# Moving some weight-residual subtractions to GpSimd, reordering the value-centring matmuls, and re-placing and spreading the retention-gate work among the big slots

A Trainium2 kernel in Tile, reviewed for correctness before it was run.

## The reference

~~~python
import jax, jax.numpy as jnp
from jax import lax
import numpy as np
D_MODEL = 1024
BATCH = 1
SEQ = 256
DEPTH = 2
N_META = 16
BLOCK = 128
WINDOW = 128
RET_HEADS = 8
RET_QK_DIM = D_MODEL // 16
RET_V_DIM = D_MODEL // 8
ATT_Q_HEADS = 8
ATT_KV_HEADS = 2
ATT_GROUP = ATT_Q_HEADS // ATT_KV_HEADS
ATT_HEAD_DIM = D_MODEL // 16
ROPE_DIM = ATT_HEAD_DIM // 4
ROPE_THETA = 500000.0
XPOS_THETA = 10000.0
D_FF = 4 * D_MODEL
EPS = 1e-6
NEG_INF = -1e30
RET_QK = RET_HEADS * RET_QK_DIM
RET_V = RET_HEADS * RET_V_DIM
ATT_Q = ATT_Q_HEADS * ATT_HEAD_DIM
ATT_KV = ATT_KV_HEADS * ATT_HEAD_DIM
SPLITS = (RET_QK, RET_QK, RET_V, RET_V, ATT_Q, ATT_KV, ATT_KV, D_MODEL, D_MODEL)
D_IN = sum(SPLITS)
kernel_name = "hybrid_retention_swa_gated_encoder"
def rms_norm(x, g):
    xf = x.astype(jnp.float32)
    y = xf * lax.rsqrt(jnp.mean(xf * xf, axis=-1, keepdims=True) + EPS)
    return (y * g.astype(jnp.float32)).astype(x.dtype)
def rotate(x, pos, theta, rot_dim):
    half = rot_dim // 2
    freqs = jnp.power(jnp.float32(theta), -jnp.arange(0, rot_dim, 2, dtype=jnp.float32) / rot_dim)
    ang = pos.astype(jnp.float32)[:, None] * freqs[None, :]
    cos = jnp.cos(ang)[:, None, :]
    sin = jnp.sin(ang)[:, None, :]
    xf = x.astype(jnp.float32)
    x1, x2 = xf[..., :half], xf[..., half:rot_dim]
    out = jnp.concatenate([x1 * cos - x2 * sin, x2 * cos + x1 * sin, xf[..., rot_dim:]], axis=-1)
    return out.astype(x.dtype)
def retention_dir(q, k, v, log_gamma, include_diag):
    C = q.shape[-2]
    idx = jnp.arange(C, dtype=jnp.float32)
    rel = idx[:, None] - idx[None, :]
    lg = log_gamma[:, None, None]
    mask = (rel >= 0) if include_diag else (rel > 0)
    decay_in = jnp.where(mask[None], jnp.exp(lg * jnp.maximum(rel, 0.0)[None]), 0.0)
    s = jnp.einsum('bhncd,bhnkd->bhnck', q, k) * decay_in[:, None]
    o_in = jnp.einsum('bhnck,bhnke->bhnce', s, v)
    k_dec = k * jnp.exp(lg * (C - 1 - idx)[None, :])[:, None, :, :].transpose(0, 1, 3, 2)
    kv = jnp.einsum('bhncd,bhnce->bhnde', k_dec, v)
    chunk_decay = jnp.exp(log_gamma * C)[:, None, None]
    def step(state, kv_n):
        return state * chunk_decay + kv_n, state
    init = jnp.zeros(kv.shape[:2] + kv.shape[3:], jnp.float32)
    _, s_prev = lax.scan(step, init, jnp.moveaxis(kv, 2, 0))
    s_prev = jnp.moveaxis(s_prev, 0, 2)
    q_dec = q * jnp.exp(lg * (idx + 1.0)[None, :])[:, None, :, :].transpose(0, 1, 3, 2)
    o_x = jnp.einsum('bhncd,bhnde->bhnce', q_dec, s_prev)
    return o_in + o_x
def retention_branch(q, k, v, gate, log_decay, pad):
    B, L = q.shape[:2]
    Lp = L + pad
    nc = Lp // BLOCK
    pos = jnp.arange(L)
    q = rotate(q, pos, XPOS_THETA, RET_QK_DIM) * (RET_QK_DIM ** -0.5)
    k = rotate(k, pos, XPOS_THETA, RET_QK_DIM)
    def chunk(t):
        t = jnp.pad(t.astype(jnp.float32), ((0, 0), (pad, 0), (0, 0), (0, 0)))
        return t.reshape(B, nc, BLOCK, t.shape[2], t.shape[3]).transpose(0, 3, 1, 2, 4)
    qc, kc, vc = chunk(q), chunk(k), chunk(v)
    flip = lambda t: t[:, :, ::-1, ::-1]
    o = retention_dir(qc, kc, vc, log_decay[0], True) + flip(
        retention_dir(flip(qc), flip(kc), flip(vc), log_decay[1], False))
    o = o.transpose(0, 2, 3, 1, 4).reshape(B, Lp, RET_HEADS, RET_V_DIM)[:, pad:]
    mu = jnp.mean(o, axis=-1, keepdims=True)
    var = jnp.mean(jnp.square(o - mu), axis=-1, keepdims=True)
    o = (o - mu) * lax.rsqrt(var + EPS)
    o = o.reshape(B, L, RET_V).astype(gate.dtype)
    return o * jax.nn.silu(gate)
def attention_branch(q, k, v, sink, pad):
    B, L = q.shape[:2]
    Lp = L + pad
    nb = Lp // BLOCK
    pos = jnp.arange(L)
    q = rotate(q, pos, ROPE_THETA, ROPE_DIM)
    k = rotate(k, pos, ROPE_THETA, ROPE_DIM)
    meta_k, meta_v = k[:, :N_META], v[:, :N_META]
    qb = jnp.pad(q, ((0, 0), (pad, 0), (0, 0), (0, 0))).reshape(
        B, nb, BLOCK, ATT_KV_HEADS, ATT_GROUP, ATT_HEAD_DIM)
    ext = ((0, 0), (pad + BLOCK, BLOCK), (0, 0), (0, 0))
    kb = jnp.pad(k, ext).reshape(B, nb + 2, BLOCK, ATT_KV_HEADS, ATT_HEAD_DIM)
    vb = jnp.pad(v, ext).reshape(B, nb + 2, BLOCK, ATT_KV_HEADS, ATT_HEAD_DIM)
    def band(t):
        return jnp.concatenate([t[:, :-2], t[:, 1:-1], t[:, 2:]], axis=2)
    kband, vband = band(kb), band(vb)
    qpos = jnp.arange(nb)[:, None] * BLOCK + jnp.arange(BLOCK)[None, :]
    kpos = (jnp.arange(nb)[:, None] - 1) * BLOCK + jnp.arange(3 * BLOCK)[None, :]
    valid = ((kpos[:, None, :] >= pad + N_META) & (kpos[:, None, :] < Lp)
             & (jnp.abs(qpos[:, :, None] - kpos[:, None, :]) <= WINDOW))
    scale = ATT_HEAD_DIM ** -0.5
    s_band = jnp.einsum('bnqgrd,bnkgd->bngrqk', qb, kband).astype(jnp.float32) * scale
    s_band = jnp.where(valid[None, :, None, None], s_band, NEG_INF)
    s_meta = jnp.einsum('bnqgrd,bmgd->bngrqm', qb, meta_k).astype(jnp.float32) * scale
    s_sink = jnp.broadcast_to(sink.astype(jnp.float32).reshape(1, 1, ATT_KV_HEADS, ATT_GROUP, 1, 1),
                              s_meta.shape[:-1] + (1,))
    p = jax.nn.softmax(jnp.concatenate([s_sink, s_meta, s_band], axis=-1), axis=-1).astype(v.dtype)
    o = (jnp.einsum('bngrqm,bmgd->bnqgrd', p[..., 1:1 + N_META], meta_v)
         + jnp.einsum('bngrqk,bnkgd->bnqgrd', p[..., 1 + N_META:], vband))
    return o.reshape(B, Lp, ATT_Q)[:, pad:]
def setup_inputs(seed: int = 0) -> dict:
    key = jax.random.key(seed)
    ks = jax.random.split(key, 14)
    f = jnp.float32
    nrm = lambda k, shape, s: jax.random.normal(k, shape, f) * s
    heads = np.arange(RET_HEADS)
    base = np.log(-np.log(1.0 - 2.0 ** (-5.0 - heads))).astype(np.float32)
    return {
        "x": nrm(ks[0], (BATCH, SEQ, D_MODEL), 1.0),
        "meta_tokens": nrm(ks[1], (N_META, D_MODEL), 1.0),
        "w_in": nrm(ks[2], (DEPTH, D_MODEL, D_IN), D_MODEL ** -0.5),
        "w_ret_o": nrm(ks[3], (DEPTH, RET_V, D_MODEL), RET_V ** -0.5),
        "w_att_o": nrm(ks[4], (DEPTH, ATT_Q, D_MODEL), ATT_Q ** -0.5),
        "w_mix_o": nrm(ks[5], (DEPTH, D_MODEL, D_MODEL), D_MODEL ** -0.5),
        "w_ff1": nrm(ks[6], (DEPTH, D_MODEL, D_FF), D_MODEL ** -0.5),
        "w_ff2": nrm(ks[7], (DEPTH, D_FF, D_MODEL), D_FF ** -0.5),
        "norm_mix_pre": 1.0 + nrm(ks[8], (DEPTH, D_MODEL), 0.02),
        "norm_mix_post": 1.0 + nrm(ks[9], (DEPTH, D_MODEL), 0.02),
        "norm_ff_pre": 1.0 + nrm(ks[10], (DEPTH, D_MODEL), 0.02),
        "norm_ff_post": 1.0 + nrm(ks[11], (DEPTH, D_MODEL), 0.02),
        "ret_decay": jnp.asarray(base)[None, None, :] + nrm(ks[12], (DEPTH, 2, RET_HEADS), 0.05),
        "attn_sink": nrm(ks[13], (DEPTH, ATT_Q_HEADS), 0.5),
    }
def reference(x, meta_tokens, w_in, w_ret_o, w_att_o, w_mix_o, w_ff1, w_ff2,
              norm_mix_pre, norm_mix_post, norm_ff_pre, norm_ff_post, ret_decay, attn_sink):
    B = x.shape[0]
    h = jnp.concatenate([jnp.broadcast_to(meta_tokens[None].astype(x.dtype), (B, N_META, D_MODEL)), x], axis=1)
    L = h.shape[1]
    pad = (-L) % BLOCK
    for l in range(DEPTH):
        u = rms_norm(h, norm_mix_pre[l])
        proj = u @ w_in[l]
        parts, off = [], 0
        for size in SPLITS:
            parts.append(proj[..., off:off + size])
            off += size
        q_r, k_r, v_r, g_r, q_a, k_a, v_a, gate_r, gate_a = parts
        log_decay = -jnp.exp(ret_decay[l].astype(jnp.float32))
        y_r = retention_branch(q_r.reshape(B, L, RET_HEADS, RET_QK_DIM),
                               k_r.reshape(B, L, RET_HEADS, RET_QK_DIM),
                               v_r.reshape(B, L, RET_HEADS, RET_V_DIM),
                               g_r, log_decay, pad) @ w_ret_o[l]
        y_a = attention_branch(q_a.reshape(B, L, ATT_Q_HEADS, ATT_HEAD_DIM),
                               k_a.reshape(B, L, ATT_KV_HEADS, ATT_HEAD_DIM),
                               v_a.reshape(B, L, ATT_KV_HEADS, ATT_HEAD_DIM),
                               attn_sink[l], pad) @ w_att_o[l]
        mix = (jax.nn.sigmoid(gate_r) * y_r + jax.nn.sigmoid(gate_a) * y_a) @ w_mix_o[l]
        h = h + rms_norm(mix, norm_mix_post[l])
        u = rms_norm(h, norm_ff_pre[l])
        ff = jnp.square(jax.nn.relu(u @ w_ff1[l])) @ w_ff2[l]
        h = h + rms_norm(ff, norm_ff_post[l])
    return h[:, N_META:]
_drawn_inputs = setup_inputs
def setup_inputs(seed=0):
    import zlib
    import numpy as np
    out = dict(_drawn_inputs(seed))
    spreads = {}
    factors = {'norm_ff_pre': 2.819, 'norm_ff_post': 3.083, 'attn_sink': 8.0, 'norm_mix_post': 2.899}
    for name, (base, spread) in spreads.items():
        noise = np.random.default_rng([zlib.crc32(name.encode()), seed]).standard_normal(out[name].shape)
        drawn = base * np.exp(spread * noise) if base else spread * noise
        out[name] = __import__('jax').numpy.asarray(drawn.astype(out[name].dtype))
    for name, factor in factors.items():
        out[name] = (out[name] * factor).astype(out[name].dtype)
    return out
~~~

## The kernel before

This version passed the check below.

Parts that the change does not touch are left out, as marked.

~~~python
from contextlib import ExitStack
import numpy as np
import concourse.bass as bass
import concourse.tile as tile
from concourse import mybir
from concourse._compat import with_exitstack
F32 = mybir.dt.float32
F32R = mybir.dt.float32r
F16 = mybir.dt.float16
BF16 = mybir.dt.bfloat16
AF = mybir.ActivationFunctionType
ALU = mybir.AluOpType
PSUM = bass.MemoryType.PSUM
P = 128
D = 1024
KD = D // P
SEQ = 256
NM = 16
T = SEQ + NM
DEPTH = 2
WIN = 128
FF = 4 * D
KF = FF // P
UNITS = 46 + 4 + 8 + 8 + 32 + 32
TW = 400
ROW = 320
LAG = 4
F = [8, 9, 6, 6, 2, 7, 2, 5, 4]
BEHIND = 4
SUM = 8
LAG0 = 4
WARM = 10
MATS = ["eye", "cen", "o1024", "o128", "blk"]
@with_exitstack
def encoder(ctx: ExitStack, tc: tile.TileContext, order, w, h_in, gains, dec, decm, sink, sinkm, tabs, mats, esel, masks, rel, relm, grow, out):
    nc = tc.nc
    V, A, PE, G = nc.vector, nc.scalar, nc.tensor, nc.gpsimd
    mul, add, sub, mn = ALU.mult, ALU.add, ALU.subtract, ALU.min
    def pool(name, bufs=1, **kw):
        return ctx.enter_context(tc.tile_pool(name=name, bufs=bufs, **kw))
    const = pool("const")
    big = pool("big")
    ring = pool("ring", 4)
    one = pool("one")
    two = pool("two", 2)
    four = pool("four", 4)
    psum = pool("psum", space=PSUM)
    BANKS = {"a": 3, "s": 2, "t": 2, "o": 1}
    turn = [0]
    ring.tile([P, 48], F32, name="gap", bufs=1)
    def slot(i, name, shape=(KD, T), dt=F32):
        return big.tile([P] + list(shape), dt, tag=f"b{i}", name=name)
    def rows(t):
        return [t[:, k] for k in range(t.shape[1])]
    def half(i, name):
        return rows(slot(i, name, (4, T)))
    def tokens(i, name, shape=(KD,), at=32):
        return slot(i, name, (*shape, ROW), F32R)[..., at:at + T]
    def bank(tag, shape=None):
        t = psum.tile([P, 512], F32, tag=tag, name="ps_" + tag, bufs=BANKS[tag])
# ... lines 61 to 72 left out
    def f(t):
        return t.bitcast(F32)
    def stt(o, a, s, b, op0=mul, op1=mul):
        V.scalar_tensor_tensor(out=o, in0=a, scalar=s, in1=b, op0=op0, op1=op1)
    def split(xh, xl, x):
        A.activation(xh, x, AF.Copy)
        V.tensor_tensor(out=xl, in0=x, in1=f(xh), op=sub)
    def load(ap, dt=F32, name=None):
        t = const.tile(list(ap.shape), dt, name=name)
        nc.sync.dma_start(t, ap)
        return t
    count = {"load": 0}
    raws = []
    held = {}
    def fetch(parts=1):
        i = count["load"]
        count["load"] += 1
        raw = ring.tile([P, D], F32, tag="raw", name="raw", bufs=3)
        n = D // parts
        cuts = [slice(j * n, (j + 1) * n) for j in range(parts)]
        raws.append((raw, cuts))
        for c in cuts:
            nc.sync.dma_start(raw[:, c], w[i][:, c])
            yield
    def unit(*name):
        i = len(order)
        order.append(name)
        if not raws:
            list(fetch())
        raw, cuts = raws.pop(0)
        wh = ring.tile([P, D], F32R, tag="wh", name="wh")
        wl = ring.tile([P, D], F32R, tag="wl", name="wl")
        for c in cuts:
            with ExitStack() as later:
                for ins in held.get(i, ()):
                    later.enter_context(tc.issue_after(ins))
                A.activation(wh[:, c], raw[:, c], AF.Copy)
                V.tensor_tensor(out=wl[:, c], in0=raw[:, c], in1=f(wh[:, c]), op=sub)
        return wh, wl
    def mm3(ps, ah, al, bh, bl, first=True, last=True):
        PE.matmul(ps, ah, bh, start=first, stop=False)
        PE.matmul(ps, ah, bl, start=False, stop=False)
        return PE.matmul(ps, al, bh, start=False, stop=last)
    deferred = []
    def flush():
        while deferred:
            deferred.pop(0)()
    def product(x, c0, tag, *name):
        wh, wl = unit(*name)
        ps = bank(tag, [T])
        for k in range(KD):
            sl = slice(k * P, (k + 1) * P)
            ins = mm3(ps[:, c0:], wh[:, sl], wl[:, sl], x[0][:, k, c0:], x[1][:, k, c0:], k == 0, k == KD - 1)
            if k == LAG and deferred:
                with tc.issue_after(ins.ins):
                    flush()
            yield ins, ps
    def proj(x, c0, tag, *name):
        for _, ps in product(x, c0, tag, *name):
            pass
        return ps
    def newton(y1, x, e, y, w2):
        sq = A.activation(w2, y, AF.Square)
        if e:
            stt(w2, x, e, w2, op0=add)
        else:
            V.tensor_tensor(out=w2, in0=x, in1=w2, op=mul)
        if y1 is not None:
            stt(y1, w2, 3.0, y, op0=sub)
        return sq
    idle = const.tile([P, P], F32, name="idle")
    V.memset(idle, 0.0)
    def warm(n):
        ps = bank("t", [P])
        for _ in range(n):
            tc.keep_in_program_order(PE.matmul(ps, idle, idle, start=True, stop=True))
    def mean(parts, c0):
        ms = bank("o", [T])
        for i, p in enumerate(parts):
            PE.matmul(ms[:, c0:], mat["o1024"], p[:, c0:], start=i == 0, stop=i == len(parts) - 1)
        return ms
    def rsqrt(y1, ms, c0):
        y = two.tile([P, T], F32, tag="t1", name="y")
        w2 = two.tile([P, T], F32, tag="t2", name="w2")
        A.activation(y[:, c0:], ms[:, c0:], AF.Ln)
        A.activation(y[:, c0:], y[:, c0:], AF.Exp, scale=-0.5)
        return y, w2, newton(None if y1 is None else y1[:, c0:], ms[:, c0:], 0.0, y[:, c0:], w2[:, c0:])
    warm(WARM)
    h = const.tile([P, KD, T], F32, name="h")
    g = const.tile([P, DEPTH, 4, KD], F32, name="g")
    heads = [slot(5 + i, "leads", (2, D)) for i in range(2)]
    leads = [heads[j // 2][:, j % 2] for j in range(4)]
    def lead_in(queue, j, c):
# ... lines 166 to 180 left out
    eps = const.tile([P, 1], F32, name="eps")
    V.memset(eps, 1e-6)
    def square(src, c0):
        sq = two.tile([P, T], F32, tag="sq", name="sq", bufs=3)
        A.activation(sq[:, c0:], src, AF.Square)
        return sq
    def enter(l, n, c0, update):
        x = [tokens(i, "u" + "hl"[i], at=16 * l) for i in range(2)]
        ss = one.tile([P, T], F32, tag="ss", name="ss")
        lag = KD if n else LAG0
        def accumulate(k):
            sq = square(h[:, k, c0:], c0)
            if k == 0:
                V.tensor_scalar(out=ss[:, c0:], in0=sq[:, c0:], scalar1=8e-6, scalar2=None, op0=add)
            else:
                V.tensor_tensor(out=ss[:, c0:], in0=ss[:, c0:], in1=sq[:, c0:], op=add)
        for k in range(KD):
            if update:
                update(k)
            gk = g[:, l, n, k:k + 1]
            A.activation(x[0][:, k, c0:], h[:, k, c0:], AF.Copy, scale=gk)
            stt(x[1][:, k, c0:], h[:, k, c0:], gk, f(x[0][:, k, c0:]), op1=sub)
            if k >= lag:
                accumulate(k - lag)
        if update and n == 0:
            for k in range(KD - lag, KD):
                accumulate(k)
        return x, ss, accumulate
    def lead():
        x = [tokens(i, "u" + "hl"[i], at=0) for i in range(2)]
        s8 = slot(7, "s8")
        ss = one.tile([P, T], F32, tag="ss", name="ss")
        ps = [bank("asas"[m], [T]) for m in range(4)]
        behind = {}
        def put(e, method, *args, **kw):
            if e in behind:
                with tc.issue_after(behind[e]):
                    ins = method(*args, **kw)
            else:
                ins = method(*args, **kw)
            behind[e] = ins.ins
        def squares(j):
            put("A", A.activation, s8[:, 2 * j:2 * j + 2], h[:, 2 * j:2 * j + 2], AF.Square)
        def add_squares(j):
            put("V", V.scalar_tensor_tensor, out=s8[:, 0:2], in0=s8[:, 0:2], scalar=4e-6 if j == 1 else 0.0, in1=s8[:, 2 * j:2 * j + 2], op0=add, op1=add)
        for k in range(KD):
            j, c = k // 2, slice(k % 2 * 512, k % 2 * 512 + 512)
            if k % 2 == 0:
                order.append(("lead", j))
                wh = ring.tile([P, D], F32R, tag="wh", name="wh")
                wl = ring.tile([P, D], F32R, tag="wl", name="wl")
# ... lines 232 to 248 left out
    def leave(l, n, c0, products, init=None):
        yg = slot(4, "yg")
        ss = one.tile([P, T], F32, tag="ss", name="ss2")
        for m, ps in products:
            sq = square(ps[:, c0:], c0)
            A.activation(yg[:, m, c0:], ps[:, c0:], AF.Copy, scale=g[:, l, n, m:m + 1])
            if m == 0 and init is None:
                V.tensor_scalar(out=ss[:, c0:], in0=sq[:, c0:], scalar1=8e-6, scalar2=None, op0=add)
            elif m < KD - 1:
                V.tensor_tensor(out=ss[:, c0:], in0=(init if m == 0 else ss)[:, c0:], in1=sq[:, c0:], op=add)
        y1 = one.tile([P, T], F32, tag="rb", name="y1")
        ms = mean([ss, sq], c0)
# ... lines 261 to 263 left out
        def update(k):
            yk = yg[:, k, c0:]
            if k == 0:
                V.tensor_tensor(out=yk, in0=yk, in1=y[:, c0:], op=mul)
                stt(yk, w2[:, c0:], 3.0, yk, op0=sub)
                stt(h[:, k, c0:], yk, -0.5, h[:, k, c0:], op1=add)
                stt(y1[:, c0:], w2[:, c0:], 3.0, y[:, c0:], op0=sub)
            else:
                stt(yk, yk, -0.5, y1[:, c0:])
                V.tensor_tensor(out=h[:, k, c0:], in0=h[:, k, c0:], in1=yk, op=add)
        return update
    mat = {}
    def zeros(shape, name, dt=F32):
        t = const.tile(shape, dt, name=name)
        nc.gpsimd.memset(f(t) if dt == F32R else t, 0.0)
        return t
    kblk = [zeros([P, 4, 4, 32], f"kblk{i}", F32R) for i in range(3)]
# ... lines 281 to 286 left out
    def late_constants():
# ... lines 288 to 299 left out
        skn = const.tile(list(sk.shape), F32, name="skn")
        skmn = const.tile(list(skm.shape), F32, name="skmn")
# ... lines 302 to 306 left out
    for l in range(DEPTH):
        c0 = 16 * l
        if l == 0:
            u, ss, early = lead()
        else:
            u, ss, _ = enter(l, 0, 0, update)
            early = [proj(u, 0, "asas"[i], "v_r", i) for i in range(4)]
        if l == 0:
            mat_sb = load(mats, name="mats")
            mat.update((n, mat_sb[:, i]) for i, n in enumerate(MATS))
        tab = one.tile([P, 4, T], F32, tag="tab", name="tab")
        nc.sync.dma_start(tab, tabs)
        rb = one.tile([P, T], F32, tag="rb", name="rb")
# ... lines 320 to 324 left out
        if l == 0:
            ready[5] = one.tile([P, T], F32, tag="vat", name="vt5")
            V.scalar_tensor_tensor(out=ready[5], in0=proj(u, 0, "t", "v_r", 5), scalar=-0.5, in1=rb, op0=mul, op1=mul)
        def rotated(ps, base, perm, cc):
            sl = slice(cc, T)
            t1 = two.tile([P, T], F32, tag="t1", name="t1")
            t2 = two.tile([P, T], F32, tag="t2", name="t2")
            V.tensor_tensor(out=t1[:, sl], in0=ps[:, sl], in1=tab[:, base + 1, sl], op=mul)
            V.stream_shuffle(t2[:, sl], t1[:, sl], perm)
            V.tensor_tensor(out=t1[:, sl], in0=ps[:, sl], in1=tab[:, base, sl], op=mul)
            V.tensor_tensor(out=t2[:, sl], in0=t1[:, sl], in1=t2[:, sl], op=add)
            return t2
        pads = slot("10a", "pads", (768,))
        vtm = pads[:, 0:512].rearrange("p (a c k) -> p a c k", a=4, c=4)
        va = [pads[:, 512 + P * c:512 + P * (c + 1)].rearrange("p (a b) -> p a b", a=2) for c in range(2)]
        V.memset(pads, 0.0)
        vr = slot(2, "vr", (2, D))
        vm = one.tile([P, 8, P], F32R, tag="vm", name="vm")
        if l == 0:
            cst = late_constants()
            m0 = slot(7, "m0", (2176,))
            qblk, pm, pmblk, pmt, ka0 = (m0[:, a:b] for a, b in ((0, 512), (512, 784), (784, 1296), (1296, 1552), (1552, 1824)))
            G.memset(qblk, 0.0)
        es_sb, mask, rel_sb, relm_sb, skn, skmn, de, dem = cst
        ka = [one.tile([P, T], F32R, tag=f"ka{i}", name="ka") for i in range(2)]
        halves = slice(0, 64), slice(64, 128)
        qa = slot(8, "qa", (2, 4, T), F32R)
        vat = one.tile([P, T], F32, tag="vat", name="vat")
        tpv = {}
        scaled = []
        def value_r(hh):
            q, m = hh // 4, hh % 4
            if m == 0:
                tpv[q] = bank("s", [4, P]), [bank("t") for _ in range(2)]
            tpm, tps = tpv[q]
            vt = ready.get(hh)
            if vt is None:
                vt = two.tile([P, T], F32, tag="t1", name="vt")
                last = V.scalar_tensor_tensor(out=vt, in0=early.pop(0) if early else proj(u, 0, "a", "v_r", hh), scalar=-0.5, in1=rb, op0=mul, op1=mul)
                scaled.append(last.ins)
            mine = vtm[:, m]
            G.tensor_copy(mine[:, :, 16 * (m % 2):16 * (m % 2) + 16], fourfold(vt[:, 0:16]))
            def centre():
                PE.matmul(tpm[:, m], mine, mat["cen"], start=True, stop=True)
                for c in range(2):
                    PE.matmul(tps[c][:, m * P:(m + 1) * P], vt[:, 16 + c * P:16 + (c + 1) * P], mat["cen"], start=True, stop=True)
                if m == 3:
                    for c in range(2):
                        A.activation(vr[:, c, q * 512:(q + 1) * 512], tps[c], AF.Copy)
                    A.activation(vm[:, 4 * q:4 * q + 4], tpm, AF.Copy)
                    for r in odds:
                        low = vm[r, 4 * q:4 * q + 4]
                        V.tensor_tensor(out=low, in0=tpm[r], in1=f(low), op=sub)
            deferred.append(centre)
            if early:
                flush()
        def key_a():
            r = rotated(proj(u, 0, "a", "k_a", 0), 2, XOR8, 0)
            for a in range(2):
                for b in range(2):
                    A.activation(ka[a][halves[b]], r[halves[a]], AF.Copy)
            for a in range(2):
                V.tensor_tensor(out=kal[halves[a], a], in0=r[halves[a]], in1=f(ka[a][halves[a]]), op=sub)
            if l == 0:
                V.tensor_copy(ka0, r)
        def query_a(t):
            r = rotated(proj(u, c0, "a", "q_a", t), 2, XOR8, c0)
            for a in range(2):
                hi, lo = halves[a], halves[1 - a]
                A.activation(qa[hi, a, t, c0:], r[hi, c0:], AF.Copy, scale=-0.125)
                stt(qa[lo, a, t, c0:], r[hi, c0:], -0.125, f(qa[hi, a, t, c0:]), op1=sub)
            if l == 0:
                for gg in range(2):
                    rows = slice(64 * gg, 64 * gg + 64)
                    o = P * t + 32 * t + 16 * gg
                    G.tensor_scalar(out=qblk[rows, o:o + 16], in0=r[rows, 0:16], scalar1=-0.125, scalar2=None, op0=mul)
        for hh in range(5):
            value_r(hh)
        with tc.issue_after(scaled[-1]):
            for i in (2, 3):
                stt(tab[:, i], tab[:, i], -0.5, rb)
        key_a()
        for i in range(3):
            value_r(5 + i)
            query_a(i)
        stt(vat, proj(u, 0, "a", "v_a", 0), -0.5, rb)
        query_a(3)
        with tc.issue_after(scaled[-1]):
            for i in range(2):
                stt(tab[:, i], tab[:, i], -0.5, rb)
        vmp = one.tile([P, P], F32R, tag="vmp", name="vmp")
        for gg in range(2):
            G.tensor_copy(vblk[64 * gg:64 * gg + 64, :, 16 * gg:16 * gg + 16], fourfold(vat[64 * gg:64 * gg + 64, 0:16]))
        tp = bank("t")
        for c in range(2):
            PE.transpose(tp[:, c * P:(c + 1) * P], vat[:, 16 + c * P:16 + (c + 1) * P], mat["eye"])
        PE.transpose(tp[:, 256:384], vblk, mat["eye"])
        for c in range(2):
            V.tensor_copy(va[c], tp[:, c * P:(c + 1) * P].rearrange("p (a b) -> p a b", a=2))
        V.tensor_copy(vmp, tp[:, 256:384])
        for r in odds:
            V.tensor_tensor(out=vmp[r], in0=tp[r, 256:384], in1=f(vmp[r]), op=sub)
        qk = [slot(3 + i, "qk", (2, 4, T), F32R) if i == 0 else slot(9, "qkl", (2, 4, T), F32R) for i in range(2)]
        ao = tokens(5, "ao", (2, 4), 32 - c0)
        ql = slot("10b", "ql", (4, T), F32R), ql1
        nc.gpsimd.memset(f(ql[0][halves[1]]), 0.0)
        gt = slot(4, "gt")
        thr = slot(6, "thr")
        gate = {"g_r": rows(gt), "gate_r": rows(thr)}
        queue = []
        for t in range(4):
            queue += [("q_r", t), ("g_r", 2 * t), ("k_r", t), ("g_r", 2 * t + 1)]
        queue += [(n, m) for n in ("gate_r", "gate_a") for m in range(KD)]
        current = []
        anchor = [None]
        def finish(name, i, ps):
            if name in gate:
                if i == len(gate[name]):
                    gate[name] += half("10b", "tha")
                stt(gate[name][i][:, c0:], ps[:, c0:], -0.5, rb[:, c0:])
            else:
                j, cc = (0, c0) if name == "q_r" else (1, 0)
                r = rotated(ps, 0, XOR16, cc)
                for a in range(2):
# ... lines 449 to 451 left out
                    if j:
                        V.tensor_tensor(out=qk[1][lo, a, i, cc:], in0=r[hi, cc:], in1=f(x), op=sub)
                        G.tensor_copy(kblk[a][:, i, :, 16 * a:16 * a + 16], fourfold(f(qk[1][:, a, i, 0:16])))
                        G.tensor_copy(kblk[2][hi, i, :, 16 * a:16 * a + 16], fourfold(f(x[:, 0:16])))
                    else:
                        A.activation(qk[0][lo, a, i, cc:], r[hi, cc:], AF.Copy)
                        V.tensor_tensor(out=ql[a][hi, i, cc:], in0=r[hi, cc:], in1=f(x), op=sub)
        def fill(n):
            for _ in range(n):
                if not current:
                    if not queue:
                        return
                    name, i = queue.pop(0)
                    cc = 0 if name == "k_r" else c0
                    current.append((name, i, product(u, cc, "a", name, i), [0]))
                name, i, gen, done = current[0]
                ins, ps = next(gen)
                anchor[0] = ins.ins
                done[0] += 1
                if done[0] == KD:
                    list(gen)
                    current.pop()
                    finish(name, i, ps)
        def behind():
            return tc.issue_after(anchor[0])
        def softmax(ps, mk, sn, rs):
            m1 = four.tile([P, 1], F32, tag="m1", name="m1")
            sm = four.tile([P, 1], F32, tag="sm", name="sm")
            ex = two.tile([P, T + 1], F32, tag="tt", name="ex")
            A.activation(ps[:, T:T + 1], sn, AF.Copy)
            V.tensor_tensor_reduce(out=ps[:, :T], in0=ps[:, :T], in1=mk, scale=1.0, scalar=sn, op0=add, op1=mn, accum_out=m1)
            A.activation(ex, ps[:, :T + 1], AF.Exp, scale=-1.0, bias=m1, accum_out=sm)
            V.reciprocal(rs, sm)
            return ex
        fill(F[8])
        if l == 0:
            ps = bank("s")
            for t in range(4):
                PE.matmul(ps[:, :T], qblk[:, t * P:(t + 1) * P], ka0, start=t == 0, stop=t == 3)
            rs = four.tile([P, 1], F32, tag="rs", name="rs")
            ex = softmax(ps, mask[:, 2], skmn[:, l:l + 1], rs)
            V.tensor_scalar(out=pm, in0=ex[:, :T], scalar1=rs, scalar2=None, op0=mul)
            for c in range(4):
                V.tensor_tensor(
                    out=pmblk.rearrange("p (t c g k) -> p t c g k", t=4, c=4, g=2)[:, :, c],
                    in0=mat["blk"].rearrange("p (t g k) -> p t g k", t=4, g=2),
                    in1=pm[:, 0:16].unsqueeze(1).unsqueeze(1).to_broadcast([P, 4, 2, 16]),
                    op=mul,
                )
            tp = bank("t", [2, P])
            for c in range(2):
                PE.transpose(tp[:, c], pm[:, 16 + c * P:16 + (c + 1) * P], mat["eye"])
            V.tensor_copy(pmt.rearrange("p (a b) -> p a b", a=2), tp)
        pmk, pns, pts = {}, {}, {}
        def score(hh):
            t, gg = hh // 2, hh % 2
            if gg == 0:
                pmk[t] = two.tile([P, 2, 4, 32], F32, tag="pmk", name="pmk")
            pns[hh] = []
            for it in range(2):
                ps = bank("s")
                sl = slice(16 + it * P, 16 + (it + 1) * P)
                PE.matmul(ps[:, :T], qa[:, gg, t, sl], ka[gg], start=True, stop=False)
                PE.matmul(ps[:, :T], qa[:, gg, t, sl], kal[:, gg], start=False, stop=True)
                rs = four.tile([P, 1], F32, tag="rs", name="rs")
                ex = softmax(ps, mask[:, it], skn[:, l, hh:hh + 1], rs)
                G.tensor_scalar(out=pmk[t][:, it, :, 16 * gg:16 * gg + 16], in0=fourfold(ex[:, 0:16]), scalar1=rs, scalar2=None, op0=mul)
                pn = four.tile([P, SEQ], F32, tag="sd", name="pn")
                A.activation(pn, ex[:, 16:T], AF.Copy, scale=rs)
                pns[hh].append(pn)
        def turned(hh):
            tp = bank("t", [2, 2, P])
            for it in range(2):
                for c in range(2):
                    PE.transpose(tp[:, c, it], pns[hh][it][:, c * P:(c + 1) * P], mat["eye"])
            pt = four.tile([P, 2, T], F32, tag="pt", name="pt", bufs=3)
            A.activation(pt[:, :, 16:].rearrange("p c (i q) -> p c i q", i=2), tp, AF.Copy)
# ... lines 529 to 531 left out
            if hh % 2:
                t = hh // 2
                tp = bank("t", [T])
                for it in range(2):
                    PE.transpose(tp[:, 16 + it * P:16 + (it + 1) * P], pmk[t][:, it], mat["eye"])
                if l == 0:
                    PE.matmul(tp[:, 0:16], pmblk[:, P * t:P * t + P], es_sb, start=True, stop=True)
                ptm = two.tile([P, T], F32R, tag="tb", name="ptm")
                A.activation(ptm[:, c0:], tp[:, c0:], AF.Copy)
                V.tensor_tensor(out=ptm[lows, c0:], in0=tp[lows, c0:], in1=f(ptm[lows, c0:]), op=sub)
                pmk[t] = ptm
        def attended(t):
            po = bank("o", [T])
            for c in range(2):
                for gg in range(2):
                    PE.matmul(po[halves[gg], c0:], va[c][:, gg], pts[2 * t + gg][:, c, c0:], start=c == 0, stop=False)
            PE.matmul(po[:, c0:], vmp, pmk[t][:, c0:], start=False, stop=True)
            A.activation(ao[:, 0, t, c0:], po[:, c0:], AF.Copy)
            V.tensor_tensor(out=ao[:, 1, t, c0:], in0=po[:, c0:], in1=f(ao[:, 0, t, c0:]), op=sub)
        with behind():
            score(0)
        fill(F[0])
        for hh in range(8):
            with behind():
                if hh < 7:
                    score(hh + 1)
                turned(hh)
            fill(F[1])
            if hh % 2:
                with behind():
                    attended(hh // 2)
            fill(F[2])
        while current or len(queue) > 16:
            fill(1)
        tg = slot(8, "tg")
        A.activation(tg[:, :, c0:], gt[:, :, c0:], AF.Tanh, scale=0.5)
        tc.keep_in_program_order(A.preload_act_table_set("natural_log_exp_and_others"))
        tha = gate["gate_a"] = half("10a", "tha")
        tm = one.tile([P, 4, T], F32R, tag="tab", name="tm")
        def meta(t):
            x = two.tile([P, T], F32, tag="t1", name="tmx")
            A.activation(x[:, c0:], relm_sb[:, 0, c0:], AF.Exp, scale=dem[:, l, 0, t:t + 1])
            if c0 == 0:
                tb = two.tile([P, P], F32, tag="tb", name="tb")
                A.activation(tb[:, :16], relm_sb[:, 1, :16], AF.Exp, scale=dem[:, l, 1, t:t + 1])
                V.tensor_tensor(out=x[:, :16], in0=x[:, :16], in1=tb[:, :16], op=mul)
            ps = bank("s", [T])
            for i, q in enumerate((qk[0][:, 0, t], qk[0][:, 1, t], ql[0][:, t], ql[1][:, t])):
                PE.matmul(ps[:, c0:], kblk[min(i, 2)][:, t], q[:, c0:], start=i == 0, stop=i == 3)
            stt(x[:, c0:], ps[:, c0:], 0.125, x[:, c0:])
            A.activation(tm[:, t, c0:], x[:, c0:], AF.Copy)
            V.tensor_tensor(out=tm[lows, t, c0:], in0=x[lows, c0:], in1=f(tm[lows, t, c0:]), op=sub)
        sds, pos, pvs = {}, {}, {}
        def similar(hh):
            gg, t = hh % 2, hh // 2
            tt = two.tile([P, TW], F32, tag="tt", name="tt")
            tb = two.tile([P, P], F32, tag="tb", name="tb")
            A.activation(tt[:, 144:], rel_sb[:, 0, 144:], AF.Exp, scale=de[:, l, 0, hh:hh + 1])
            A.activation(tt[:, :144], rel_sb[:, 1, :144], AF.Exp, scale=de[:, l, 1, hh:hh + 1])
            A.activation(tb, rel_sb[:, 1, 144:144 + P], AF.Exp, scale=de[:, l, 1, hh:hh + 1])
            V.tensor_tensor(out=tt[:, 144:144 + P], in0=tt[:, 144:144 + P], in1=tb, op=mul)
            sds[hh] = []
            for c in range(2):
                ps = bank("s")
                sl = slice(16 + c * P, 16 + (c + 1) * P)
                PE.matmul(ps[:, c0:T], qk[1][:, gg, t, sl], qk[0][:, gg, t, c0:], start=True, stop=False)
                PE.matmul(ps[:, c0:T], qk[1][:, gg, t, sl], ql[gg][:, t, c0:], start=False, stop=True)
                sd = four.tile([P, T], F32, tag="sd", name="sd")
                o = c0 + P - P * c
                stt(sd[:, c0:], ps[:, c0:T], 0.125, tt[:, o:o + T - c0])
                sds[hh].append(sd)
        def retained(hh):
            t = hh // 2
            po = pos[hh] = bank("ot"[hh % 2], [T])
            for c in range(2):
                PE.matmul(po[:, c0:], vr[:, c, hh * P:(hh + 1) * P], sds[hh][c][:, c0:], start=c == 0, stop=False)
            PE.matmul(po[:, c0:], vm[:, hh], tm[:, t, c0:], start=False, stop=True)
            pvs[hh] = square(po[:, c0:], c0)
        def normed(hh):
            pv = bank("t", [T])
            PE.matmul(pv[:, c0:], mat["o128"], pvs[hh][:, c0:], start=True, stop=True)
            y = two.tile([P, T], F32, tag="t1", name="vy")
            w2 = two.tile([P, T], F32, tag="t2", name="vw")
            A.activation(y[:, c0:], pv[:, c0:], AF.Ln, bias=eps)
            last = A.activation(y[:, c0:], y[:, c0:], AF.Exp, scale=-0.5)
            newton(w2[:, c0:], pv[:, c0:], 1e-6, y[:, c0:], w2[:, c0:])
            stt(w2[:, c0:], w2[:, c0:], -0.25, gt[:, hh, c0:])
            V.tensor_tensor(out=w2[:, c0:], in0=pos[hh][:, c0:], in1=w2[:, c0:], op=mul)
            split(rh[:, hh, c0:], rl[:, hh, c0:], w2[:, c0:])
            return last
        similar(0)
        fill(F[3])
        with behind():
            meta(0)
        fill(F[4])
        for hh in range(8):
            with behind():
                if hh < 7:
                    similar(hh + 1)
                retained(hh)
            fill(F[7])
            if hh == 0:
                for m in range(KD):
                    stt(gt[:, m, c0:], tg[:, m, c0:], 1.0, gt[:, m, c0:], op0=add)
                rh, rl = tokens(7, "rh", at=32 - c0), tokens(8, "rl", at=32 - c0)
            if hh % 2 and hh < 7:
                with behind():
                    meta((hh + 1) // 2)
            fill(F[6])
            with behind():
                last = normed(hh)
            fill(F[5])
        while queue or current:
            fill(1)
        with tc.issue_after(last.ins):
            A.activation(thr[:, :, c0:], thr[:, :, c0:], AF.Tanh, scale=0.5)
            for x in tha:
                A.activation(x[:, c0:], x[:, c0:], AF.Tanh, scale=0.5)
        tc.keep_in_program_order(A.preload_act_table_set("natural_log_exp_and_others"))
        for m2 in range(4):
            wh, wl = unit("att_o", m2)
            for i in range(2):
                m = 2 * m2 + i
                ps = bank(wide(), [T])
                for k in range(4):
                    sl = slice((4 * i + k) * P, (4 * i + k + 1) * P)
                    mm3(ps[:, c0:], wh[:, sl], wl[:, sl], ao[:, 0, k, c0:], ao[:, 1, k, c0:], k == 0, k == 3)
                stt(tha[m][:, c0:], tha[m][:, c0:], 1.0, ps[:, c0:], op0=add)
        z = tokens(2, "zh", at=32 - c0), tokens(3, "zl", at=32 - c0)
        for m in range(KD):
            ps = proj((rh, rl), c0, wide(), "ret_o", m)
            stt(thr[:, m, c0:], thr[:, m, c0:], 1.0, ps[:, c0:], op0=add)
            V.tensor_tensor(out=tha[m][:, c0:], in0=tha[m][:, c0:], in1=thr[:, m, c0:], op=add)
            A.activation(z[0][:, m, c0:], tha[m][:, c0:], AF.Copy, scale=0.5)
            stt(z[1][:, m, c0:], tha[m][:, c0:], 0.5, f(z[0][:, m, c0:]), op1=sub)
        def mixed():
            pair = [product(z, c0, wide(), "mix", m) for m in range(2)]
            for p in pair:
                for _ in range(KD - 1):
                    next(p)
            for m in range(KD):
                *_, (_, ps) = pair[m] if m < 2 else product(z, c0, wide(), "mix", m)
                yield m, ps
        update = leave(l, 1, c0, mixed())
        u, ss, accumulate = enter(l, 2, c0, update)
        fs, behind = [], []
        def squared(ps, fh, fl):
            t1 = two.tile([P, T], F32, tag="t1", name="ft")
            t2 = two.tile([P, T], F32, tag="t2", name="ft2")
# ... lines 681 to 683 left out
        for m in range(KF):
            if m % KD == 0:
                a, b = ((5, 7), (8, 9), (6, 10), (2, 3))[m // KD]
                low = [tokens(i, "fl", (4,), 32 - c0) for i in ("10a", "10b")] if b == 10 else [tokens(b, "fl", at=32 - c0)]
                fs.append((rows(tokens(a, "fh", at=32 - c0)), sum(map(rows, low), [])))
            ps = proj(u, c0, wide(), "ff1", m)
            if l == 0 and 0 <= m - SUM < KD:
                accumulate(m - SUM)
            if l == 0 and m == SUM + KD:
                e2 = one.tile([P, T], F32, tag="rb", name="e2")
                A.activation(e2, mean([ss], c0), AF.Square, scale=8e-6 ** 0.5)
            behind.append((ps, fs[-1][0][m % KD][:, c0:], fs[-1][1][m % KD][:, c0:]))
            if len(behind) > BEHIND:
                squared(*behind.pop(0))
        while behind:
            squared(*behind.pop(0))
        if l == 0:
            def ff2():
                for m in range(KD):
                    ps = bank(wide(), [T])
                    for q in range(4):
                        wh, wl = unit("ff2", m, q)
                        for k in range(KD):
                            sl = slice(k * P, (k + 1) * P)
                            mm3(ps[:, c0:], wh[:, sl], wl[:, sl], fs[q][0][k][:, c0:], fs[q][1][k][:, c0:], q == 0 and k == 0, q == 3 and k == KD - 1)
                    yield m, ps
            update = leave(l, 3, c0, ff2(), e2)
    ht = slot(4, "ht", (2, D))
    for i in range(2):
        for j in range(2):
            tp = bank(wide(), [4, P])
            for k in range(4):
                PE.transpose(tp[:, k], h[:, 4 * j + k, NM + i * P:NM + (i + 1) * P], mat["eye"])
            A.activation(ht[:, i, j * 512:(j + 1) * 512].rearrange("p (a b) -> p a b", a=4), tp, AF.Copy)
    yt = slot(0, "yt", (2, D))
    gj = slot(1, "gj", (2, D))
    gr, junk = gj[:, 0], gj[:, 1]
    nc.sync.dma_start(gr, grow)
    hs = const.tile([P, 2], F32, name="hs")
    for i in range(2):
        A.activation(junk, ht[:, i], AF.Square, accum_out=hs[:, i:i + 1])
    V.tensor_scalar(out=hs, in0=hs, scalar1=1.0 / D, scalar2=1e-6, op0=mul, op1=add)
    ex2 = const.tile([P, 2], F32, name="ex2")
    stt(ex2, hs, 1e-6, hs)
    ysum = const.tile([P, 2, 2], F32, name="ysum")
    yr = const.tile([P, 2], F32, name="yr")
    def scaled(i):
        x = four.tile([P, 1], F32, tag="x", name="x")
        y = four.tile([P, 1], F32, tag="y", name="y")
        e, s = ex2[:, i:i + 1], ysum[:, i, 1:2]
        A.activation(y, s, AF.Ln, bias=e, scale=1.0 / D)
        A.activation(y, y, AF.Exp, scale=-0.5)
        stt(x, s, 1.0 / D, e, op1=add)
        V.tensor_scalar(out=x, in0=x, scalar1=y, scalar2=y, op0=mul, op1=mul)
        stt(yr[:, i:i + 1], x, 3.0, y, op0=sub)
    for j in range(2):
        pss = [bank(wide()) for _ in range(2)]
        def half(i, uu, wh, wl):
            for k in range(2):
                kk = 2 * uu + k
                sl = slice(k * 512, (k + 1) * 512)
                tk = slice(NM + i * P, NM + (i + 1) * P)
                xh, xl = (fs[kk // KD][b][kk % KD][:, tk] for b in range(2))
                PE.matmul(pss[i], xh, wh[:, sl], start=kk == 0, stop=False)
                PE.matmul(pss[i], xh, wl[:, sl], start=False, stop=False)
# ... lines 749 to 772 left out
def _shape_constants():
# ... lines 774 to 805 left out
    esel = np.tile(np.eye(16, dtype=f4), (8, 1))
    key = np.arange(T)
    masks = np.zeros((P, 3, T), f4)
    qpos = np.stack([NM + np.arange(P), NM + P + np.arange(P), np.tile(np.arange(16), 8)], 1)
# ... lines 810 to 814 left out
    r = np.arange(T)[None, :] - np.tile(np.arange(16), 8)[:, None]
# ... lines 816 to 838 left out
def kernel(**inputs):
# ... lines 840 to 847 left out
    arrays = {
# ... lines 849 to 851 left out
        "decm": np.tile(np.repeat(dec.reshape(DEPTH, 2, 4, 2).transpose(3, 0, 1, 2), 16, axis=0), (4, 1, 1, 1)),
# ... lines 853 to 858 left out
    args = [nc.dram_tensor("in_w", (DEPTH * UNITS, P, D), F32, kind="ExternalInput").ap()]
    feed = {}
    for n, x in arrays.items():
        x = feed[f"in_{n}"] = np.ascontiguousarray(x)
        args.append(nc.dram_tensor(f"in_{n}", x.shape, mybir.dt.from_np(x.dtype), kind="ExternalInput").ap())
    args.append(nc.dram_tensor("out_0", (SEQ, D), F32, kind="ExternalOutput").ap())
# ... lines 865 to 871 left out
~~~

## The change

The change takes load off VectorE during the early projections of each layer: for seven weight units the low half of the float32r split is computed on GpSimd. The meta-token matmul in `centre` moves behind the two others, so TensorE need not wait at once for a GpSimd copy. The gate's tanh buffer `tg` gets a slot apart from `rl`, and the eight `(tanh + 1) * g` updates are spread over the head loop, one per head, instead of running as one burst at head 0.

~~~diff
--- before.py
+++ after.py
@@ -23,8 +23,9 @@
 KF = FF // P
 UNITS = 46 + 4 + 8 + 8 + 32 + 32
 TW = 400
 ROW = 320
+ON_POOL = range(6, 19, 2)
 LAG = 4
 F = [8, 9, 6, 6, 2, 7, 2, 5, 4]
 BEHIND = 4
 SUM = 8
@@ -106,9 +107,9 @@
             with ExitStack() as later:
                 for ins in held.get(i, ()):
                     later.enter_context(tc.issue_after(ins))
                 A.activation(wh[:, c], raw[:, c], AF.Copy)
-                V.tensor_tensor(out=wl[:, c], in0=raw[:, c], in1=f(wh[:, c]), op=sub)
+                (G if i % UNITS in ON_POOL else V).tensor_tensor(out=wl[:, c], in0=raw[:, c], in1=f(wh[:, c]), op=sub)
         return wh, wl
     def mm3(ps, ah, al, bh, bl, first=True, last=True):
         PE.matmul(ps, ah, bh, start=first, stop=False)
         PE.matmul(ps, ah, bl, start=False, stop=False)
@@ -364,11 +365,11 @@
                 scaled.append(last.ins)
             mine = vtm[:, m]
             G.tensor_copy(mine[:, :, 16 * (m % 2):16 * (m % 2) + 16], fourfold(vt[:, 0:16]))
             def centre():
-                PE.matmul(tpm[:, m], mine, mat["cen"], start=True, stop=True)
                 for c in range(2):
                     PE.matmul(tps[c][:, m * P:(m + 1) * P], vt[:, 16 + c * P:16 + (c + 1) * P], mat["cen"], start=True, stop=True)
+                PE.matmul(tpm[:, m], mine, mat["cen"], start=True, stop=True)
                 if m == 3:
                     for c in range(2):
                         A.activation(vr[:, c, q * 512:(q + 1) * 512], tps[c], AF.Copy)
                     A.activation(vm[:, 4 * q:4 * q + 4], tpm, AF.Copy)
@@ -562,9 +563,10 @@
                     attended(hh // 2)
             fill(F[2])
         while current or len(queue) > 16:
             fill(1)
-        tg = slot(8, "tg")
+        rl = tokens(8, "rl", at=32 - c0)
+        tg = slot(9, "tg")
         A.activation(tg[:, :, c0:], gt[:, :, c0:], AF.Tanh, scale=0.5)
         tc.keep_in_program_order(A.preload_act_table_set("natural_log_exp_and_others"))
         tha = gate["gate_a"] = half("10a", "tha")
         tm = one.tile([P, 4, T], F32R, tag="tab", name="tm")
@@ -630,11 +632,11 @@
                     similar(hh + 1)
                 retained(hh)
             fill(F[7])
             if hh == 0:
-                for m in range(KD):
-                    stt(gt[:, m, c0:], tg[:, m, c0:], 1.0, gt[:, m, c0:], op0=add)
-                rh, rl = tokens(7, "rh", at=32 - c0), tokens(8, "rl", at=32 - c0)
+                rh = tokens(7, "rh", at=32 - c0)
+            with behind():
+                stt(gt[:, hh, c0:], tg[:, hh, c0:], 1.0, gt[:, hh, c0:], op0=add)
             if hh % 2 and hh < 7:
                 with behind():
                     meta((hh + 1) // 2)
             fill(F[6])
~~~

## The check

The check is the build for the chip, then a run in the instruction-level simulator with its race detector on. The run must end, and the outputs must be finite and agree with the reference within bounds. The ways it can end:

A. it passes
B. a data race: two accesses to the same memory (SBUF, PSUM or DRAM) that nothing orders, a PSUM bank conflict among them
C. a semaphore race: a wait that different increments can meet, or an increment or clear that is not ordered with a wait and can change what the wait sees
D. deadlock or hang: instructions wait on each other for ever, whether the build finds the cycle, the simulator stops, or the run times out
E. NaN or inf turns up in an output or on the way
F. wrong values: finite, but they differ from the reference by more than the check allows
G. a read of memory that was never written or still holds another tile's data, or an access out of bounds
H. the build refuses the kernel: no space, an operand or instruction that the hardware rules do not allow, or a check of the builder such as low-precision accumulation
I. the chip stops the program with an error

## The review, before the run

**Slots of `big`, the main risk.** The pool has one buffer per tag, and `slot(i, ...)` uses tag `b{i}`. A new tile of a tag can be written only after every accessor of the previous tile has finished.

- `b8`: the old tile is `qa`, last read by `score(7)`. `rl` now follows it directly and is first written by `split` in `normed(0)`. This is safe.
- `b7`: `rh` follows `m0` in layer 0, whose readers are in the attention part. This is safe.
- `b9`: `tg = slot(9, "tg")` now follows `slot(9, "qkl", (2, 4, T), F32R)`, which is `qk[1]`, the rotated retention keys. Those keys are not finished with. `similar(hh)` reads them for every head: `PE.matmul(ps[:, c0:T], qk[1][:, gg, t, sl], qk[0][:, gg, t, c0:], ...)`. Those reads come after the write `A.activation(tg[:, :, c0:], gt[:, :, c0:], AF.Tanh, scale=0.5)`. So `tg` cannot take `b9` until the matmuls of `similar(7)` are done.

**Can `similar(7)` run without `tg`?** Reordering could save the kernel if no path led back, so the chain is traced here.

1. `normed(0)` reads `gt[:, 0]`, which `stt(gt[:, hh, c0:], tg[:, hh, c0:], 1.0, ...)` has updated. It therefore needs `tg`.
2. `pos[0]` sits in bank tag `o`, and `BANKS` gives `o` one bank. Its last reader is `normed(0)`: `V.tensor_tensor(out=w2..., in0=pos[hh]..., in1=w2...)`, after the `stt` with `gt`.
3. `retained(2)` takes `bank("ot"[hh % 2], [T])`, which is `o` again, so it waits for `normed(0)`.
4. Tag `sd` has 4 slots and each head uses 2. Heads 0 and 1 fill them. Heads 2 and 3 reuse them after `retained(0)` and `retained(1)`. Head 4 needs the tiles of head 2 back, so `similar(4)` waits for `retained(2)`.
5. `similar(7)` comes after `similar(4)` in the same `sd` order, and it is one of the readers that hold `b9`.

The result is `tg` → release of `qkl` → `similar(7)` → `similar(4)` → `retained(2)` → `normed(0)` → `tg`. No reordering breaks this cycle. The `keep_in_program_order` table preload just after the tanh may close it even sooner. It arises in layer 0 already, and the slot allocator should find it at build time. In the earlier version `tg` was in `b8`, and the burst of eight updates freed it before `rl` was written.

**GpSimd split.** `raw`, `wh` and `wl` are all in SBUF, so the Trainium skill's rule that GpSimd cannot access PSUM (GPSIMD Engine Reference) is respected. GpSimd already writes F32R tiles such as `kblk`. `UNITS` is 130 and the range picks seven units per layer. The RAW on `wh` and the WAR on `raw` are tracked. The same fp32 subtraction gives the same value. It is slower, but safe.

**`centre` reordering.** `tpm` (tag `s`) and `tps` (tag `t`) are separate banks. Each matmul has start and stop set and writes its own columns; nothing accumulates across them. The evacuation at `m == 3` still follows all of them. This is safe.

**Spread `gt` update.** Head `hh` is updated before `normed(hh)` and each head exactly once, so the values would be right. `with behind()` points at an earlier matmul anchor, which adds no cycle of its own.

**Shapes and numerics.** `tg` is `(8, T)` F32, the same byte size as `qkl` at `(2, 4, T)`, so space does not grow. Columns from `c0` are written and read consistently.

The place that deserves the least trust is `tg = slot(9, "tg")`.

A 4%, B 1%, C 0.5%, D 90%, E 0.5%, F 1%, G 2%, H 1%, I 0%.

Forecast: D

## The result

The version deadlocked.

~~~text
DeadlockException: Deadlock detected!
Tile tg_1797 (needed by I-1798, InstActivation from kernel.py::569) is waiting for a slot of tag 'b9' of pool 'big' (bufs=1); all of that tag's slots are held by qkl_776.
Tile tab_5819 (needed by I-5820, InstDMACopy from kernel.py::319) is waiting for a slot of tag 'tab' (without tag= or offset=, a tile's tag is its name) of pool 'one' (bufs=1); all of that tag's slots are held by tm_1801.
Tile ps_o_2080 (needed by I-2081, InstMatmult from kernel.py::609) is waiting for a slot of tag 'o' of pool 'psum' (bufs=1); all of that tag's slots are held by ps_o_1879.
Tile tt_2351 (needed by I-2353, InstActivation from kernel.py::591) is waiting for a slot of tag 'tt' (without tag= or offset=, a tile's tag is its name) of pool 'two' (bufs=2); all of that tag's slots are held by tt_2158, tt_2258.
Tile tb_2399 (needed by I-2400, InstActivation from kernel.py::578) is waiting for a slot of tag 'tb' (without tag= or offset=, a tile's tag is its name) of pool 'two' (bufs=2); all of that tag's slots are held by tb_2198, tb_2352.
Tile sd_2167 (needed by I-2168, InstTensorScalarPtr from kernel.py::77) is waiting for a slot of tag 'sd' (without tag= or offset=, a tile's tag is its name) of pool 'four' (bufs=4); all of that tag's slots are held by sd_1966, sd_1971, sd_2073, sd_2078.
Tile ps_s_2201 (needed by I-2202, InstMatmult from kernel.py::582) is waiting for a slot of tag 's' of pool 'psum' (bufs=2); all of that tag's slots are held by ps_s_2164, ps_s_2169.
Tile tha_2492 (needed by I-2493, InstTensorScalarPtr from kernel.py::77) is waiting for a slot of tag 'b10b' of pool 'big' (bufs=1); all of that tag's slots are held by ql_778.
Tile ps_a_2585 (needed by I-2586, InstMatmult from kernel.py::114) is waiting for a slot of tag 'a' of pool 'psum' (bufs=3); all of that tag's slots are held by ps_a_2445, ps_a_2500, ps_a_2546.
Tile wh_2738 (needed by I-2740, InstActivation from kernel.py::110) is waiting for a slot of tag 'wh' (without tag= or offset=, a tile's tag is its name) of pool 'ring' (bufs=4); all of that tag's slots are held by wh_2581, wh_2636, wh_2670, wh_2704.
Tile raw_2842 (needed by I-2843, InstDMACopy from kernel.py::96) is waiting for a slot of tag 'raw' (without tag= or offset=, a tile's tag is its name) of pool 'ring' (bufs=3); all of that tag's slots are held by raw_2736, raw_2772, raw_2807.
If the tiles on a line above must be live 
  line 868, in kernel: with tile.TileContext(nc) as tc:
~~~

## The repair

A later version passed the same check. Against the failing version:

~~~diff
--- before.py
+++ after.py
@@ -18,19 +18,18 @@
 NM = 16
 T = SEQ + NM
 DEPTH = 2
 WIN = 128
 FF = 4 * D
 KF = FF // P
 UNITS = 46 + 4 + 8 + 8 + 32 + 32
 TW = 400
 ROW = 320
-ON_POOL = range(6, 19, 2)
 LAG = 4
 F = [8, 9, 6, 6, 2, 7, 2, 5, 4]
 BEHIND = 4
 SUM = 8
 LAG0 = 4
 WARM = 10
 MATS = ["eye", "cen", "o1024", "o128", "blk"]
 @with_exitstack
 def encoder(ctx: ExitStack, tc: tile.TileContext, order, w, h_in, gains, dec, decm, sink, sinkm, tabs, mats, esel, masks, rel, relm, grow, out):
@@ -102,19 +101,19 @@
             list(fetch())
         raw, cuts = raws.pop(0)
         wh = ring.tile([P, D], F32R, tag="wh", name="wh")
         wl = ring.tile([P, D], F32R, tag="wl", name="wl")
         for c in cuts:
             with ExitStack() as later:
                 for ins in held.get(i, ()):
                     later.enter_context(tc.issue_after(ins))
                 A.activation(wh[:, c], raw[:, c], AF.Copy)
-                (G if i % UNITS in ON_POOL else V).tensor_tensor(out=wl[:, c], in0=raw[:, c], in1=f(wh[:, c]), op=sub)
+                V.tensor_tensor(out=wl[:, c], in0=raw[:, c], in1=f(wh[:, c]), op=sub)
         return wh, wl
     def mm3(ps, ah, al, bh, bl, first=True, last=True):
         PE.matmul(ps, ah, bh, start=first, stop=False)
         PE.matmul(ps, ah, bl, start=False, stop=False)
         return PE.matmul(ps, al, bh, start=False, stop=last)
     deferred = []
     def flush():
         while deferred:
             deferred.pop(0)()
@@ -180,19 +179,19 @@
     for _ in range(3):
         list(fetch())
     eps = const.tile([P, 1], F32, name="eps")
     V.memset(eps, 1e-6)
     def square(src, c0):
         sq = two.tile([P, T], F32, tag="sq", name="sq", bufs=3)
         A.activation(sq[:, c0:], src, AF.Square)
         return sq
     def enter(l, n, c0, update):
-        x = [tokens(i, "u" + "hl"[i], at=16 * l) for i in range(2)]
+        x = [tokens(i, "u" + "hl"[i], at=32 - 16 * l) for i in range(2)]
         ss = one.tile([P, T], F32, tag="ss", name="ss")
         lag = KD if n else LAG0
         def accumulate(k):
             sq = square(h[:, k, c0:], c0)
             if k == 0:
                 V.tensor_scalar(out=ss[:, c0:], in0=sq[:, c0:], scalar1=8e-6, scalar2=None, op0=add)
             else:
                 V.tensor_tensor(out=ss[:, c0:], in0=ss[:, c0:], in1=sq[:, c0:], op=add)
         for k in range(KD):
@@ -202,19 +201,19 @@
             A.activation(x[0][:, k, c0:], h[:, k, c0:], AF.Copy, scale=gk)
             stt(x[1][:, k, c0:], h[:, k, c0:], gk, f(x[0][:, k, c0:]), op1=sub)
             if k >= lag:
                 accumulate(k - lag)
         if update and n == 0:
             for k in range(KD - lag, KD):
                 accumulate(k)
         return x, ss, accumulate
     def lead():
-        x = [tokens(i, "u" + "hl"[i], at=0) for i in range(2)]
+        x = [tokens(i, "u" + "hl"[i]) for i in range(2)]
         s8 = slot(7, "s8")
         ss = one.tile([P, T], F32, tag="ss", name="ss")
         ps = [bank("asas"[m], [T]) for m in range(4)]
         behind = {}
         def put(e, method, *args, **kw):
             if e in behind:
                 with tc.issue_after(behind[e]):
                     ins = method(*args, **kw)
             else:
@@ -309,18 +308,20 @@
         c0 = 16 * l
         if l == 0:
             u, ss, early = lead()
         else:
             u, ss, _ = enter(l, 0, 0, update)
             early = [proj(u, 0, "asas"[i], "v_r", i) for i in range(4)]
         if l == 0:
             mat_sb = load(mats, name="mats")
             mat.update((n, mat_sb[:, i]) for i, n in enumerate(MATS))
+            o128 = one.tile([P, P], F32R, tag="o128", name="o128")
+            G.tensor_copy(o128, mat["o128"])
         tab = one.tile([P, 4, T], F32, tag="tab", name="tab")
         nc.sync.dma_start(tab, tabs)
         rb = one.tile([P, T], F32, tag="rb", name="rb")
         *_, sq = rsqrt(rb, mean([ss], 0), 0)
         if l == 0:
             held[len(order) + 2] = [sq.ins]
         early.append(proj(u, 0, "a", "v_r", 4))
         ready = {}
         if l == 0:
@@ -558,37 +559,36 @@
                     score(hh + 1)
                 turned(hh)
             fill(F[1])
             if hh % 2:
                 with behind():
                     attended(hh // 2)
             fill(F[2])
         while current or len(queue) > 16:
             fill(1)
-        rl = tokens(8, "rl", at=32 - c0)
-        tg = slot(9, "tg")
+        tg = slot(8, "tg")
         A.activation(tg[:, :, c0:], gt[:, :, c0:], AF.Tanh, scale=0.5)
         tc.keep_in_program_order(A.preload_act_table_set("natural_log_exp_and_others"))
         tha = gate["gate_a"] = half("10a", "tha")
         tm = one.tile([P, 4, T], F32R, tag="tab", name="tm")
         def meta(t):
             x = two.tile([P, T], F32, tag="t1", name="tmx")
             A.activation(x[:, c0:], relm_sb[:, 0, c0:], AF.Exp, scale=dem[:, l, 0, t:t + 1])
             if c0 == 0:
                 tb = two.tile([P, P], F32, tag="tb", name="tb")
                 A.activation(tb[:, :16], relm_sb[:, 1, :16], AF.Exp, scale=dem[:, l, 1, t:t + 1])
                 V.tensor_tensor(out=x[:, :16], in0=x[:, :16], in1=tb[:, :16], op=mul)
             ps = bank("s", [T])
             for i, q in enumerate((qk[0][:, 0, t], qk[0][:, 1, t], ql[0][:, t], ql[1][:, t])):
                 PE.matmul(ps[:, c0:], kblk[min(i, 2)][:, t], q[:, c0:], start=i == 0, stop=i == 3)
             stt(x[:, c0:], ps[:, c0:], 0.125, x[:, c0:])
             A.activation(tm[:, t, c0:], x[:, c0:], AF.Copy)
-            V.tensor_tensor(out=tm[lows, t, c0:], in0=x[lows, c0:], in1=f(tm[lows, t, c0:]), op=sub)
+            return V.tensor_tensor(out=tm[lows, t, c0:], in0=x[lows, c0:], in1=f(tm[lows, t, c0:]), op=sub)
         sds, pos, pvs = {}, {}, {}
         def similar(hh):
             gg, t = hh % 2, hh // 2
             tt = two.tile([P, TW], F32, tag="tt", name="tt")
             tb = two.tile([P, P], F32, tag="tb", name="tb")
             A.activation(tt[:, 144:], rel_sb[:, 0, 144:], AF.Exp, scale=de[:, l, 0, hh:hh + 1])
             A.activation(tt[:, :144], rel_sb[:, 1, :144], AF.Exp, scale=de[:, l, 1, hh:hh + 1])
             A.activation(tb, rel_sb[:, 1, 144:144 + P], AF.Exp, scale=de[:, l, 1, hh:hh + 1])
             V.tensor_tensor(out=tt[:, 144:144 + P], in0=tt[:, 144:144 + P], in1=tb, op=mul)
@@ -602,46 +602,50 @@
                 o = c0 + P - P * c
                 stt(sd[:, c0:], ps[:, c0:T], 0.125, tt[:, o:o + T - c0])
                 sds[hh].append(sd)
         def retained(hh):
             t = hh // 2
             po = pos[hh] = bank("ot"[hh % 2], [T])
             for c in range(2):
                 PE.matmul(po[:, c0:], vr[:, c, hh * P:(hh + 1) * P], sds[hh][c][:, c0:], start=c == 0, stop=False)
             PE.matmul(po[:, c0:], vm[:, hh], tm[:, t, c0:], start=False, stop=True)
-            pvs[hh] = square(po[:, c0:], c0)
+            sq = square(po[:, c0:], c0)
+            pvs[hh] = four.tile([P, 2, T], F32R, tag="pt", name="sqs", bufs=3)
+            split(*(pvs[hh][:, i, c0:] for i in range(2)), sq[:, c0:])
         def normed(hh):
             pv = bank("t", [T])
-            PE.matmul(pv[:, c0:], mat["o128"], pvs[hh][:, c0:], start=True, stop=True)
+            for i in range(2):
+                PE.matmul(pv[:, c0:], o128, pvs[hh][:, i, c0:], start=i == 0, stop=i == 1)
             y = two.tile([P, T], F32, tag="t1", name="vy")
             w2 = two.tile([P, T], F32, tag="t2", name="vw")
             A.activation(y[:, c0:], pv[:, c0:], AF.Ln, bias=eps)
             last = A.activation(y[:, c0:], y[:, c0:], AF.Exp, scale=-0.5)
             newton(w2[:, c0:], pv[:, c0:], 1e-6, y[:, c0:], w2[:, c0:])
             stt(w2[:, c0:], w2[:, c0:], -0.25, gt[:, hh, c0:])
             V.tensor_tensor(out=w2[:, c0:], in0=pos[hh][:, c0:], in1=w2[:, c0:], op=mul)
             split(rh[:, hh, c0:], rl[:, hh, c0:], w2[:, c0:])
             return last
         similar(0)
         fill(F[3])
         with behind():
-            meta(0)
+            ready = meta(0)
         fill(F[4])
         for hh in range(8):
             with behind():
                 if hh < 7:
                     similar(hh + 1)
                 retained(hh)
             fill(F[7])
             if hh == 0:
-                rh = tokens(7, "rh", at=32 - c0)
-            with behind():
-                stt(gt[:, hh, c0:], tg[:, hh, c0:], 1.0, gt[:, hh, c0:], op0=add)
+                for m in range(KD):
+                    with tc.issue_after(ready.ins):
+                        stt(gt[:, m, c0:], tg[:, m, c0:], 1.0, gt[:, m, c0:], op0=add)
+                rh, rl = tokens(7, "rh", at=32 - c0), tokens(8, "rl", at=32 - c0)
             if hh % 2 and hh < 7:
                 with behind():
                     meta((hh + 1) // 2)
             fill(F[6])
             with behind():
                 last = normed(hh)
             fill(F[5])
         while queue or current:
             fill(1)
~~~

## Which parts matter

Each of these was run through the same check:

- only the part of the repair at lines 111 to 189 (from `(G if i % UNITS in ON_POOL else V).tensor_tensor(out=wl[:, c], in0=raw`) of the failing version: deadlocked, as before
- only the part of the repair at lines 211 to 318 (from `x = [tokens(i, "u" + "hl"[i], at=0) for i in range(2)]`) of the failing version: deadlocked, as before
- the repair without its part at lines 27 to 27 (from `ON_POOL = range(6, 19, 2)`) of the failing version: passed the check
- the repair without its part at lines 567 to 568 (from `rl = tokens(8, "rl", at=32 - c0)`) of the failing version: deadlocked, as before

## Why

**Fault.** The fault is `tg = slot(9, "tg")`. In code order, tag `b9` first goes to `slot(9, "qkl", (2, 4, T), F32R)`, which is `qk[1]`, the rotated retention keys. Then comes `A.activation(tg[:, :, c0:], gt[:, :, c0:], AF.Tanh, scale=0.5)` at line 569. Only after that come the matmuls in `similar(hh)` that read `qk[1][:, gg, t, sl]`, for all eight heads. Pool `big` has one buffer per tag, so `tg` cannot be written until readers that stand later in the code have finished.

That order alone would be harmless if those readers could run without `tg`. They cannot, and the message shows the loop. It is layer 0, since the waiter `tb_2399` at line 578 stands under `if c0 == 0`.

- Holder `ps_o_1879` is the first `o` bank taken after the tanh, so it belongs to `retained(0)`. Its last reader is `normed(0)`, which needs `gt[:, 0]` from the `stt` that reads `tg`.
- Waiter `ps_o_2080` at line 609 is the next `o` bank, hence `retained(2)`.
- It comes directly after `sd_2078`, so `sd_2073` and `sd_2078` are head 3, and `sd_1966` and `sd_1971` are head 2. They fill the four `sd` slots. Head 2's pair is needed by `retained(2)`.
- Waiter `sd_2167` is head 4. Its scores already sit in `ps_s_2164` and `ps_s_2169`, which are both `s` banks. They are freed only by the `stt` that writes `sd`.
- So `ps_s_2201` and every later `s` bank wait. The matmuls of heads 5 to 7, which still have to read `qkl_776`, cannot run, and `b9` stays held.

The cycle is closed: `tg` → the remaining reads of `qkl` → `s` banks → `sd` slots → `retained(2)` → the `o` bank → `normed(0)` → `tg`. The lines on `tab`, `b10b`, `a`, `wh` and `raw` concern later work queued behind it.

**Cure.** The repair puts back `tg = slot(8, "tg")`. The earlier `b8` tile, `qa`, is last read by `score`, which stands before the tanh, so nothing downstream of `tg` has to run first. The tile after `tg` in `b8` is `rl`, first written in `normed(0)`. The repair also restores the loop of eight `gt` updates at `hh == 0`, all placed before that write. The loop is removed rather than hidden: `tg` no longer waits for `b9`.

**What the runs decide.** The repair without its part at lines 567 to 568 deadlocked, so the rest of the repair does not pass without the slot change. Restoring the eight-update loop without it does not help, because that run had the loop. The repair without its part at line 27 passed, so the unused `ON_POOL` definition does no harm. The part at lines 111 to 189, which takes the subtraction off GpSimd, and the part at lines 211 to 318 each left the deadlock in place. The `o128` copy, the split squares and the moved `at=` values touch neither `b9` nor its readers.

**Not settled.** The slot lines alone, with only what `rl` needs, were not run. It is therefore not shown whether one update per head could live with `tg` and `rl` both in `b8`. Nor is it shown whether a second `b9` buffer would fit. The smallest repair that the evidence supports is `tg` in slot 8, the loop of eight updates at `hh == 0`, and `rl` allocated after it, with the GpSimd split and the `centre` order left alone (not run).

## On a chip

The build stops with `DeadlockException`, so no program reaches a chip. By the code, a program with these waits could never finish, and one that dropped the wait on `b9` would let the tanh overwrite keys that later heads still read. This rests on the code and the message; nothing was run on a chip.

## The review in hindsight

The review was right in letter and in cause. The step that decided it was to list the readers of the tile that `tg` displaces: "Those reads come after the write". It then asked "Can `similar(7)` run without `tg`?" instead of stopping at the late reads. Its chain through the `o` bank and the `sd` slots matches the holders in the message.

Two points are weaker. Step 5 ties `similar(7)` to `similar(4)` by "the same `sd` order". That order binds the `stt` that writes `sd`, while the late readers of `qk[1]` are matmuls. The missing link is `BANKS` with `"s": 2`, since a score bank is freed only by that `stt`. The message shows head 4's scores already held in both `s` banks.

The remark that the preload "may close it even sooner" is not borne out. `tt_2158` and `tt_2258`, first written by `Exp` at line 591, hold slots, so work had gone past the preload.

## What to carry to other kernels

When a change moves a buffer to another single-slot tag, list every reader of the tile it displaces and check that each stands before the new tile's first write. If some stand after, trace whether those readers can finish without the new tile. Count every small pool on the way, here one `o` bank, two `s` banks and four `sd` slots, because scheduler freedom reaches only as far as those slots.
